# A change to a kernel

A Trainium2 kernel in raw Bass. Each change is traced through the code before it is run; then its result is given, and at the end why.

## The inputs

From the reference program:

~~~python
D_MODEL = 1024
BATCH = 1
SEQ = 1024
DEPTH = 1
DEC_BATCH = 8
DEC_SEQ = 8
PAST_LEN = 4096
PAGE_SIZE = 128
N_HEADS = 8
KV_HEADS = 2
HPG = N_HEADS // KV_HEADS
HEAD_DIM = 64
ATT_W = N_HEADS * HEAD_DIM
KV_W = KV_HEADS * HEAD_DIM
N_BRANCH = 3
L_CMP = 32
L_SEL = 64
CMP_PER_SEL = L_SEL // L_CMP
N_SEL = 16
N_FORCED = 3
N_TOP = N_SEL - N_FORCED
WINDOW = 512
Q_BLK = 128
SCALE = HEAD_DIM ** -0.5
ROT_DIM = HEAD_DIM // 4
ROPE_THETA = 500000.0
POOL_WINDOWS = (2, 4, 8, 16)
POOL_GROUPS = len(POOL_WINDOWS)
POOL_W = D_MODEL - ATT_W
POOL_GC = POOL_W // POOL_GROUPS
POOL_HIST = max(POOL_WINDOWS) - 1
MIX_W = ATT_W + POOL_W
OFF_KVC = ATT_W
OFF_KVS = OFF_KVC + 2 * KV_W
OFF_KVW = OFF_KVS + 2 * KV_W
OFF_GATE = OFF_KVW + 2 * KV_W
OFF_POOL = OFF_GATE + N_HEADS * N_BRANCH
IN_W = OFF_POOL + POOL_W
D_FF = -(-8 * D_MODEL // (3 * 256)) * 256
EPS = 1e-6
NEG = -1e30
kernel_name = 'nsa_pool_parallel_hybrid_step'
_drawn_inputs = setup_inputs
def setup_inputs(seed: int = 0) -> dict:
    key = jax.random.key(seed)
    ks = jax.random.split(key, 24)
    n_pages = PAST_LEN // PAGE_SIZE
    n_pool = (5 * DEC_BATCH * n_pages + 3) // 4
    win_buf = min(WINDOW, PAST_LEN)
    nrm = jax.random.normal
    f32 = jnp.float32
    page_table = jax.random.permutation(ks[7], n_pool)[:DEC_BATCH * n_pages]
    page_table = page_table.reshape(DEC_BATCH, n_pages).astype(jnp.int32)
    return {
        'x_prompt': nrm(ks[0], (BATCH, SEQ, D_MODEL), f32),
        'x_sample': nrm(ks[1], (DEC_BATCH, DEC_SEQ, D_MODEL), f32),
        'cache_kv_cmp': nrm(ks[2], (DEPTH, n_pool, PAGE_SIZE, 2, KV_HEADS, HEAD_DIM), f32),
        'cache_kv_sel': nrm(ks[3], (DEPTH, n_pool, PAGE_SIZE, 2, KV_HEADS, HEAD_DIM), f32),
        'cache_kv_win': nrm(ks[4], (DEPTH, DEC_BATCH, win_buf, 2, KV_HEADS, HEAD_DIM), f32),
        'state_pool': nrm(ks[5], (DEPTH, DEC_BATCH, POOL_HIST, POOL_W), f32),
        'page_table': page_table,
        'g_pre_mix': 1.0 + 0.1 * nrm(ks[8], (DEPTH, D_MODEL), f32),
        'g_post_mix': 1.0 + 0.1 * nrm(ks[9], (DEPTH, D_MODEL), f32),
        'g_pre_ffn': 1.0 + 0.1 * nrm(ks[10], (DEPTH, D_MODEL), f32),
        'g_post_ffn': 1.0 + 0.1 * nrm(ks[11], (DEPTH, D_MODEL), f32),
        'w_in': nrm(ks[12], (DEPTH, D_MODEL, IN_W), f32) * D_MODEL ** -0.5,
        'cmp_pos': (1.0 + 0.1 * nrm(ks[13], (DEPTH, L_CMP, 2, HEAD_DIM), f32)) / L_CMP,
        'w_cmp': nrm(ks[14], (DEPTH, 2, HEAD_DIM, HEAD_DIM), f32) * HEAD_DIM ** -0.5,
        'w_pool': nrm(ks[15], (DEPTH, POOL_GROUPS, POOL_GC, POOL_GC), f32) * POOL_GC ** -0.5,
        'pool_scale': 1.0 + 0.1 * nrm(ks[16], (DEPTH, POOL_W), f32),
        'w_out': nrm(ks[17], (DEPTH, MIX_W, D_MODEL), f32) * MIX_W ** -0.5,
        'w_gate': nrm(ks[18], (DEPTH, D_MODEL, D_FF), f32) * D_MODEL ** -0.5,
        'w_up': nrm(ks[19], (DEPTH, D_MODEL, D_FF), f32) * D_MODEL ** -0.5,
        'w_down': nrm(ks[20], (DEPTH, D_FF, D_MODEL), f32) * D_FF ** -0.5,
    }
def setup_inputs(seed=0):
    import zlib
    import numpy as np
    out = dict(_drawn_inputs(seed))
    spreads = {}
    factors = {'cmp_pos': 7.414}
    for name, (base, spread) in spreads.items():
        noise = np.random.default_rng([zlib.crc32(name.encode()), seed]).standard_normal(out[name].shape)
        drawn = base * np.exp(spread * noise) if base else spread * noise
        out[name] = __import__('jax').numpy.asarray(drawn.astype(out[name].dtype))
    for name, factor in factors.items():
        out[name] = (out[name] * factor).astype(out[name].dtype)
    return out
~~~

## The kernel

This version passes the check below. Parts that the changes do not touch are left out, as marked.

~~~python
from contextlib import ExitStack
import concourse.bass as bass
from concourse import mybir
F32 = mybir.dt.float32
F16 = mybir.dt.float16
I32 = mybir.dt.int32
U32 = mybir.dt.uint32
ALU = mybir.AluOpType
ACT = mybir.ActivationFunctionType
AX = mybir.AxisListType.X
P = 128
D = 1024
KD = D // P
SEQ = 1024
NT = SEQ // P
SB, ST = 8, 8
NS = SB * ST
TOK = SEQ + NS
TILES = NT + 1
PAST = 4096
# ... lines 21 to 23 left out
H, G, HPG, HD = 8, 2, 4, 64
ATT = H * HD
KV = G * HD
KVR = 2 * KV
LC, LS = 32, 64
WIN = 512
# ... lines 30 to 36 left out
ZKV = 3 * KVR + NGATE
# ... lines 38 to 40 left out
NEG = -1e30
SCALE = HD ** -0.5
WS = 32.0
ROT = 16
# ... lines 45 to 47 left out
RAW = 4
CONST = {}
_n = 0
# ... lines 51 to 57 stand in the diff
NEARLY = CONST["win_mask"][0]
def constants():
    import numpy as np
    c = np.zeros((P, NCONST), np.float32)
    def put(name, a):
        o, w = CONST[name]
        a = np.asarray(a, np.float32)
        c[:a.shape[0], o:o + w] = a.reshape(a.shape[0], w)
# ... lines 66 to 83 left out
    rg, rj, rt = r // 32, r // 8 % 4, r % 8
# ... lines 85 to 88 left out
    put("head_mask", np.repeat((rg * 4 + rj)[:, None] == np.arange(H)[None, :], 3, axis=1))
    put("cmp_off", (p % 4)[:, None] * NCH + np.arange(NCH)[None, :])
# ... lines 91 to 101 stand in the diff
    def __init__(self, eng, sem):
        self.eng, self.sem, self.base, self.n = eng, sem, 0, 0
    def __call__(self, ins):
        ins.then_inc(self.sem, 1)
        self.n += 1
        self.eng.wait_ge(self.sem, self.base + self.n)
    def loop(self, count, per):
        start = self.base + self.n
        return start, start + count * per
    def at(self, base):
        self.base, self.n = base, 0
def program(nc, a, out):
    ctx = ExitStack()
    with ctx:
        sem_names = {}
        def sem(name):
            if name not in sem_names:
                sem_names[name] = ctx.enter_context(nc.semaphore(name))
            return sem_names[name]
        arena = ctx.enter_context(nc.sbuf_tensor("arena", [P, 52400], F32))
        psum = ctx.enter_context(nc.psum_tensor("psum", [P, 8, 512], F32))
# ... lines 123 to 146 left out
        z_all = keep(TILES, ZKV)
# ... lines 148 to 153 left out
        after_tokens = keep.at
# ... lines 155 to 171 left out
        assert tokens_at + IN_SLOTS * INW <= summ_at
        raw_in = [arena[:, tokens_at + k * INW:tokens_at + (k + 1) * INW] for k in range(IN_SLOTS)]
# ... lines 174 to 192 stand in the diff
        hist = rs(PW)
        prod_p = rs(NT, KVR)
# ... lines 195 to 218 left out
        neg_m = rp(4)
        row_sum = rp(4)
# ... lines 221 to 249 stand in the diff
        ident = const("ident")
        rope_tab = const("rope").rearrange("p (t r) -> p t r", t=TILES)
# ... lines 252 to 267 left out
        pe_due = sem("pe_due")
# ... lines 269 to 273 left out
        def bank(b):
            return psum[:, b, :]
# ... lines 276 to 390 left out
        def setup_dve(dve, step, rotate):
# ... lines 392 to 482 left out
            step(nc.vector.memset(sel_mask, 0.0))
# ... lines 484 to 489 stand in the diff
            step(nc.vector.reciprocal(cmp_sum, cmp_sum))
# ... lines 491 to 496 left out
            for i in range(NT):
                dve.wait_ge(pc_applied, i + 1)
                for g in range(G):
                    c = i * H + g * HPG
                    ins = nc.vector.tensor_tensor(mixT[:, 0:HPG, i * P + g * HD:i * P + (g + 1) * HD],
                                                  bank(i)[:, g * 256:(g + 1) * 256].rearrange("p (j d) -> p j d", j=HPG),
                                                  cmp_sum[:, c:c + HPG].unsqueeze(2).broadcast_to([P, HPG, HD]), ALU.mult)
# ... lines 504 to 511 stand in the diff
            pool.wait_ge(setup_pe_done, 3)
            fix = const("pool_fix").rearrange("p (k h) -> p k h", k=4)
            for k in range(4):
                src = uT[:, k, :]
                for n in range(k + 1):
                    d = 1 << n
                    dst = pool_a[n % 2]
                    step(nc.gpsimd.tensor_tensor(dst[:, 2 * d - 1:PCOL], src[:, 2 * d - 1:PCOL], src[:, d - 1:PCOL - d], ALU.add))
                    src = dst
# ... lines 521 to 524 left out
        y_done, y_saved = sem("y_done"), sem("y_saved")
# ... lines 526 to 544 left out
        s_done, m_ready, p_ready, t_done, pv_done, o_used, q_ready = (sem(n) for n in (
            "s_done", "m_ready", "p_ready", "t_done", "pv_done", "o_used", "q_ready"))
        pT_saved = [sem(f"pT_saved{x}") for x in range(2)]
        NPASS = 0
# ... lines 549 to 592 left out
        def every_pass(eng, step_of, chain=None):
# ... lines 594 to 625 left out
            def turn(qt, j, p, n):
                x = p % 2
                y, half, _ = qt.group(j, p, n)
                if n == 0:
                    pe.wait_ge(p_ready, qt.count(j, p) + 3)
                pe.wait_ge(pT_saved[y], half + 1)
                for m, block in enumerate(qt.groups[p][n]):
                    ins = pe.transpose(bank(4 + y)[:, m * P:(m + 1) * P], probs[x][:, block[4]:block[4] + P], ident)
                ins.then_inc(t_done, 1)
# ... lines 635 to 700 left out
            def soften(qt, j, p, turned):
                x = p % 2
                if turned is not None:
                    act.wait_ge(t_done, turned)
                act.wait_ge(m_ready, qt.count(j, p) + 1)
                for u, (kind, g) in enumerate(qt.passes[p]):
                    n = qt.keys[kind][1] * P
                    S = psum[:, 2 * x:2 * x + 2, :].rearrange("p a n -> p (a n)")[:, u * 512:u * 512 + n]
                    ins = nc.scalar.activation(probs[x][:, u * 512:u * 512 + n], S, ACT.Exp, bias=neg_m[:, 2 * x + u:2 * x + u + 1],
                                               accum_out=row_sum[:, 2 * x + u:2 * x + u + 1])
                ins.then_inc(p_ready, 1)
# ... lines 712 to 728 left out
        def prompt_dve(dve, step):
# ... lines 730 to 747 left out
            def weights(qt, j, p):
# ... lines 749 to 757 left out
            def mix(qt, j, p):
                x = p % 2
                dve.wait_ge(pv_done, qt.count(j, p) + 1)
                dve.wait_ge(o_used, qt.count(j, p) + 2)
                for u, (_, g) in enumerate(qt.passes[p]):
                    head = mixT[:, bass.ds(j, 1), qt.i * P + g * HD:qt.i * P + (g + 1) * HD].rearrange("p a d -> p (a d)")
                    ins = nc.vector.scalar_tensor_tensor(head, bank(6 + x)[:, u * HD:(u + 1) * HD], coef[:, 2 * x + u:2 * x + u + 1],
                                                         head, ALU.mult, ALU.add)
                ins.then_inc(o_used, 1)
# ... lines 767 to 782 left out
            first = q_tiles[0]
# ... lines 784 to 786 left out
            every_pass(dve, step_of, step)
# ... lines 788 to 1027 stand in the diff
        h2T = parts(rf(KD * TOK), KD)
        fT = arena[:, h2T_at:h2T_at + KD * TOK].rearrange("p (k n) -> p k n", k=KD)
# ... lines 1030 to 1035 left out
        rt = Region(after_tokens + KD * TOK)
        w_out = parts(rt(KD * D), KD)
# ... lines 1038 to 1062 left out
        mix_ready, o_done, o_std, x1_done, x1_std, xn_ready, h2_turned, h2_ready = (sem(n) for n in (
# ... lines 1064 to 1066 left out
        act_mixed, act_high = sem("act_mixed"), sem("act_high")
        gu_loaded, gu_done, silu_done, act_ready = sem("gu_loaded"), sem("gu_done"), sem("silu_done"), sem("act_ready")
        down_loaded, down_done, down_saved = sem("down_loaded"), sem("down_done"), sem("down_saved")
# ... lines 1070 to 1142 left out
        def ffn_pe(pe):
# ... lines 1144 to 1156 left out
            def turn(t, s):
                n = rows_of(t)
                pe.wait_ge(xn_ready, t + 1)
                if isinstance(t, int) and t:
                    pe.wait_ge(h2_read, t)
                for k in range(KD):
                    ins = pe.transpose(bank(4 + k // 4)[:, k % 4 * P:k % 4 * P + n], xn[s][0:n, k * P:(k + 1) * P], ident[0:n, 0:n])
                ins.then_inc(h2_turned, 1)
# ... lines 1165 to 1193 left out
            with pe.Fori(0, KD // 2) as m:
                for s in range(2):
                    pe.wait_ge(down_split, m * 2 + s + 1)
                    for c, (c0, c1) in enumerate(TC):
                        pe.wait_ge(down_saved, m * 6 + (3 * s + c + 1))
                        product(bank(3 * s + c), d_parts[s], actT, FT, c0, c1).then_inc(down_done, 1)
# ... lines 1200 to 1213 left out
            turn_back(NT, 0)
        def ffn_act(act):
# ... lines 1216 to 1223 stand in the diff
            def rms(src, s, n, junk, col, done, step, eps="eps"):
                step(nc.scalar.activation(junk, src, ACT.Square, accum_out=col(0)))
                nc.scalar.activation(col(1), col(0), ACT.Sqrt, scale=1.0 / D, bias=const(eps)[0:n]).then_inc(done, 1)
            step = Chain(act, sem("act_norm_step"))
            def norms(t, s):
                n = rows_of(t)
                act.wait_ge(o_done, t + 3)
# ... lines 1231 to 1234 left out
            def high(t, s):
                n = rows_of(t)
                act.wait_ge(h2_read, t + 1)
                nc.scalar.activation(h2T[0][:, :, bass.ds(t * P, n)], h2_f[s][:, :, 0:n], ACT.Copy).then_inc(h2_high, 1)
# ... lines 1239 to 1245 left out
            start, end = step.loop(7, 2)
# ... lines 1247 to 1260 left out
            def gate(f, s):
                for c, (c0, c1) in enumerate(TC):
                    act.wait_ge(gu_done, f * 3 + (c + 1))
                    act.wait_ge(act_ready, f * 3 + (c + 1))
                    nc.scalar.activation(silu_out[c][:, 0:c1 - c0], bank(2 * c)[:, 0:c1 - c0], ACT.Silu, scale=1.0 / WS).then_inc(silu_done, 1)
                    act.wait_ge(act_mixed, f * 3 + (c + 4))
                    nc.scalar.activation(actT[0][:, bass.ds(f, 1), c0:c1].rearrange("p a n -> p (a n)"),
                                         silu_out[c][:, 0:c1 - c0], ACT.Copy).then_inc(act_high, 1)
# ... lines 1269 to 1281 left out
            def down(k, s):
                for c, (c0, c1) in enumerate(TC):
                    act.wait_ge(down_done, k * 3 + (c + 1))
                    nc.scalar.activation(fT[:, bass.ds(k, 1), c0:c1].rearrange("p a n -> p (a n)"),
                                         bank(3 * s + c)[:, 0:c1 - c0], ACT.Copy, scale=1.0 / WS).then_inc(down_saved, 1)
# ... lines 1287 to 1298 left out
            start, end = step.loop(NT, 1)
# ... lines 1300 to 1304 left out
            norm_f(NT, 0)
        def ffn_dve(dve, step):
# ... lines 1307 to 1313 stand in the diff
            def wide(s, n):
                return psum[0:n, 2 * s:2 * s + 2, :].rearrange("p a n -> p (a n)")
            def x1_of(t, n):
                return x1[0:n, t, :] if isinstance(t, int) else x1[0:n, bass.ds(t, 1), :].rearrange("p a d -> p (a d)")
            def residual(t, s, loads):
# ... lines 1319 to 1324 left out
                nc.vector.tensor_tensor(x1_of(t, n), x1_of(t, n), x_res[s][0:n, :], ALU.add).then_inc(x1_done, 1)
            def normed(t, s):
# ... lines 1327 to 1330 left out
                nc.vector.tensor_scalar(xn[s][0:n, :], x1_of(t, n), c(3), None, ALU.mult).then_inc(xn_ready, 1)
# ... lines 1332 to 1389 left out
            def finish(t, s, stores):
# ... lines 1391 to 1396 left out
                nc.vector.tensor_tensor(y_slot[s][0:n, :], y_slot[s][0:n, :], x1_of(t, n), ALU.add).then_inc(y_ready, 1)
            start, end = step.loop(NT, 2)
# ... lines 1399 to 1403 left out
            finish(NT, 0, 16 * (NT // 2 + 1))
        block = ctx.enter_context(nc.Block())
# ... lines 1406 to 1413 stand in the diff
            ptab = a["page_table"].rearrange("b j -> j b")
# ... lines 1415 to 1421 left out
            sp.dma_start(cmp_pos, a["cmp_pos"].rearrange("o l c d -> o (l c) d").broadcast_to([P, 2 * LC, HD])).then_inc(misc_loaded, 16)
# ... lines 1423 to 1429 left out
            sp.dma_start(win_out[:, 0:WIN - ST, :], new_win[:, ST:WIN, :]).then_inc(stored, 16)
            pool_out = out["pool_sample"].rearrange("l b h c -> (l b) h c")
            pool_in = a["state_pool"].rearrange("l b h c -> (l b) h c")
            sp.dma_start(pool_out[:, 0:HIST - ST, :], pool_in[:, ST:HIST, :]).then_inc(stored, 16)
# ... lines 1434 to 1449 left out
            for name, c0 in (("kv_cmp", 0), ("kv_sel", KVR)):
                dst = out[name + "_prompt"].rearrange("l b (t p) k g d -> p (l b t) (k g d)", p=P)
                sp.dma_start(dst, z_all[:, 0:NT, c0:c0 + KVR]).then_inc(stored, 16)
                dst = out[name + "_sample"].rearrange("l b t k g d -> (l b t) (k g d)")
# ... lines 1454 to 1646 left out
            def turn(t, s):
                pe.wait_ge(x_scaled, t + 1)
                for k in range(KD):
                    ins = pe.transpose(xT_ps[:, k, :], x_slot[s][:, k * P:(k + 1) * P], ident)
                ins.then_inc(xT_done, 1)
# ... lines 1652 to 1716 left out
~~~

## The check

Each version is built for the chip and then run in the instruction-level simulator with its race detector on. The run must end, and the outputs must be finite and agree with the reference within bounds. A version can fail by a data race, a semaphore race, a deadlock, NaN or inf, wrong values, a read of memory that it has not written, or a refusal by the build. The simulator fills memory that was never written with NaN and refuses most reads of bytes that still belong to an earlier tile.

## Change 1, to the kernel above

~~~diff
--- before.py
+++ after.py
@@ -51,7 +51,7 @@
 for _name, _w in (("ident", 128), ("rope", TILES * 2 * ROT), ("rope_cmp", 2 * ROT), ("causal", 128),
                   ("far", 128), ("cmp_mask", NT * NC_P), ("place", 60), ("jsum", 64), ("pool_fix", 4 * HIST),
                   ("head_mask", NGATE), ("cmp_off", NCH), ("sel_off", 2), ("eps", 1), ("eps_ws", 1),
-                  ("win_mask", WIN), ("new_mask", SB * NS), ("gate_pick", SB * NS)):
+                  ("win_mask", WIN // 2), ("new_mask", SB * NS), ("gate_pick", SB * NS)):
     CONST[_name] = (_n, _w)
     _n += _w
 NCONST = _n
@@ -91,11 +91,13 @@
     put("sel_off", (p % 4)[:, None] * 2 + np.arange(2)[None, :])
     put("eps", np.full((P, 1), EPS))
     put("eps_ws", np.full((P, 1), EPS * WS * WS))
-    tok = (np.arange(P)[None, :] * 4 + np.arange(4)[:, None]).reshape(-1)
-    put("win_mask", np.where(tok[None, :] > rt[:, None], 0.0, NEG))
+    row, half = p % NS, p // NS
+    rt2 = row % 8
+    tok = np.arange(P)[None, None, :] * 4 + 2 * half[:, None, None] + np.arange(2)[None, :, None]
+    put("win_mask", np.where(tok > rt2[:, None, None], 0.0, NEG))
     kb, kt = r // 8, r % 8
     b = np.arange(SB)
-    put("new_mask", np.where((kb[None, None, :] == b[None, :, None]) & (kt[None, None, :] <= rt[:, None, None]), 0.0, NEG))
+    put("new_mask", np.where((kb[None, None, :] == b[None, :, None]) & (kt[None, None, :] <= rt2[:, None, None]), 0.0, NEG))
     put("gate_pick", ((r // 8)[:, None, None] == b[None, :, None]) & ((r % 8)[:, None, None] == rt[None, None, :]))
     return c
 class Chain:
@@ -174,19 +176,21 @@
         r2 = Region(after_tokens)
         mixT = r2(KD, TOK)
         late = r2(NCONST - NEARLY)
+        scores_at = r2.at - CONST["gate_pick"][1]
         w_pool = r2(4, P)
         w_cmp = r2(2, P)
         ckT_p = r2(G, NC_P)
         cv_p = r2(KV)
         ckT_s = r2(SB, P)
+        assert scores_at + PAST // 2 + NS + WIN // 2 <= r2.at
         cv_s = r2(SB, KV)
         p_cmp = r2(SB, P)
         sel_mask = r2(SB, P)
         q_bd = r2(SB, NS)
         g_mix = r2(SB, 3)
-        v_new = r2(2, KV)
+        v_new = r2(2, KV + 1)
         kT_new = r2(2, NS)
-        raw_sel = [r2(LC, KVR), None]
+        raw_sel = [r2(LC, KVR)]
         work_at = r2.at
         rs = Region(work_at - LC * KVR)
         pos_rep = rs(2, HD)
@@ -221,29 +225,26 @@
         coef = rp(4)
         pool_a = [summ.rearrange("p b r -> p (b r)")[:, 0:PCOL], rp(PCOL)]
         rq = Region(tokens_at)
-        raw_sel[1] = rq(LC, KVR)
-        s_all = rq(PAST + 2 * NS + WIN)
-        kT_cur = [rq(4 * P) for _ in range(2)]
-        pT_s = [rq(8, NS) for _ in range(2)]
+        raw_sel += [rq(LC, KVR) for _ in range(2)]
+        S_W = PAST // 2 + NS + WIN // 2
+        s_all = [Region(scores_at)(S_W), rq(S_W)]
         raw_win = [rq(4, KVR) for _ in range(2)]
         assert rq.at <= after_tokens
-        rows_b = rq.at
-        assert rows_b + 3 * D <= after_tokens
         rq = Region(work_at)
-        q_s = [rq(NS) for _ in range(2)]
-        pc_s = [rq(P) for _ in range(2)]
-        c_max = rq(12)
+        kT_cur = [rq(4 * P) for _ in range(4)]
+        pT_s = [rq(4, P) for _ in range(3)]
+        c_max = rq(8)
+        top = rq(2)
+        top_other = rq(2)
         neg_s = rq(2)
-        sum_s = rq(6)
-        coef_s = rq(6)
+        coef_s = rq(4)
         o_s = rq(HD)
-        raw_out = [rq(KD - 3, D), arena[:, rows_b:rows_b + 3 * D].rearrange("p (k n) -> p k n", k=3)]
+        raw_out = raw_sel[2].rearrange("p c r -> p (c r)").rearrange("p (k n) -> p k n", k=KD)
         pt_i = ctx.enter_context(nc.sbuf_tensor("pt_i", [P, SB], I32))
         pt_f = ctx.enter_context(nc.sbuf_tensor("pt_f", [P, SB], F32))
         idx_f = ctx.enter_context(nc.sbuf_tensor("idx_f", [P, SB, NCH], F32))
         cmp_idx = ctx.enter_context(nc.sbuf_tensor("cmp_idx", [P, SB * NCH], I32))
         sel_idx = ctx.enter_context(nc.sbuf_tensor("sel_idx", [P, (SB + 1) * 2], I32))
-        sel_cur = [[ctx.enter_context(nc.sbuf_tensor(f"sel_cur{s}{h}", [P, 1], I32)) for h in range(2)] for s in range(2)]
         def const(name):
             o, w = CONST[name]
             return cst[:, o:o + w] if o < NEARLY else late[:, o - NEARLY:o - NEARLY + w]
@@ -484,6 +485,7 @@
             step(nc.vector.tensor_scalar(
                 sel_mask[0:NS, :, 2:P - 2].rearrange("p b (n c) -> p b n c", c=2),
                 cand[2][0:NS, :, 0:NCAND].unsqueeze(3).broadcast_to([NS, SB, NCAND, 2]), -0.5, NEG, ALU.is_ge, ALU.mult))
+            step(nc.vector.tensor_copy(sel_mask[NS:P], sel_mask[0:NS]))
             dve.wait_ge(pc_exp, 1)
             step(nc.vector.tensor_reduce(cmp_sum.rearrange("p (t h) -> p t h", t=NT), pc, AX, ALU.add))
             step(nc.vector.tensor_scalar(cmp_sum, cmp_sum, 1e-30, None, ALU.max))
@@ -504,8 +506,9 @@
             ins.then_inc(setup_dve_done, 1)
         def setup_pool(pool, step):
             projection_over(pool)
+            nc.gpsimd.memset(v_new[0:NS, :, 0:1], 1.0)
             for c, c0 in enumerate((KVR, 2 * KVR)):
-                nc.gpsimd.tensor_copy(v_new[0:NS, c, :], z_all[0:NS, NT, c0 + KV:c0 + 2 * KV])
+                nc.gpsimd.tensor_copy(v_new[0:NS, c, 1:KV + 1], z_all[0:NS, NT, c0 + KV:c0 + 2 * KV])
             nc.gpsimd.tensor_copy(kT_new[:, 0, :], ksT[:, SEQ:TOK])
             nc.gpsimd.tensor_copy(kT_new[:, 1, :], kwT[:, SEQ:TOK]).then_inc(new_saved, 1)
             pool.wait_ge(hist_in, 1)
@@ -788,240 +791,286 @@
             save_heads(dve, copy, 0)
         sel_rows = a["cache_kv_sel"].rearrange("l n (r c) k g d -> (l n r) (c k g d)", c=LC // 2)
         out_loaded = sem("out_loaded")
-        sel_loaded, win_loaded = [sem("sel_loaded0"), sem("sel_loaded1")], [sem("win_loaded0"), sem("win_loaded1")]
-        sel_cur_ready, sel_due, rows_ready = sem("sel_cur_ready"), sem("sel_due"), sem("rows_ready")
-        k_turned, kT_ready, chunk_done, chunk_saved = sem("k_turned"), sem("kT_ready"), sem("chunk_done"), sem("chunk_saved")
-        top_ready, w_ready, pt_done, sample_pv, sample_mixed, o_turned, sample_saved = (sem(n) for n in (
-            "top_ready", "w_ready", "pt_done", "sample_pv", "sample_mixed", "o_turned", "sample_saved"))
+        sel_loaded = [sem(f"sel_loaded{s}") for s in range(3)]
+        win_loaded = [sem("win_loaded0"), sem("win_loaded1")]
+        ones_set, k_turned, kT_ready, chunk_done, chunk_saved = (sem(n) for n in ("ones_set", "k_turned", "kT_ready", "chunk_done", "chunk_saved"))
+        top_ready, w_ready, pt_done, values_done, sample_mixed, o_turned, sample_saved = (sem(n) for n in (
+            "top_ready", "w_ready", "pt_done", "values_done", "sample_mixed", "o_turned", "sample_saved"))
         pt_saved = [sem(f"pt_saved{x}") for x in range(2)]
-        NKC = PAST // 512
-        NEW_AT, WIN_AT = PAST, PAST + 2 * NS
-        PARTS = [(0, 1024), (1024, 2048), (2048, 3072), (3072, PAST + NS), (PAST + NS, PAST + 2 * NS + WIN)]
+        NEW_AT, WIN_AT = PAST // 2, PAST // 2 + NS
+        NPAIR = 4
+        TURNS = [0, 4, 1, 5, 2, 6, 3, 7, 8]
+        def saved_group(n):
+            b, q = divmod(n, 5)
+            return (pt_saved[0], 3 * b + q // 2 + 1) if q % 2 == 0 else (pt_saved[1], 2 * b + q // 2 + 1)
         def tokens_over(eng):
             eng.wait_ge(y_done, 4)
             eng.wait_ge(stored, 16 * n_token_stores[0])
         def sample_sp(sp):
             win_rows = a["cache_kv_win"].rearrange("l b (p r) k g d -> (l b) p r (k g d)", r=4)
             tokens_over(sp)
-            for s in range(2):
-                sp.dma_start(raw_win[s], win_rows[s]).then_inc(win_loaded[s], 16)
-            sp.wait_ge(o_used, NPASS + 2)
-            sp.wait_ge(q_ready, NT * HPG + 1)
-            sp.wait_ge(y_saved, 4)
+            for b in range(SB):
+                if b >= 2:
+                    sp.wait_ge(values_done, 5 * (b - 1))
+                sp.dma_start(raw_win[b % 2], win_rows[b]).then_inc(win_loaded[b % 2], 16)
             for g in range(G):
-                sp.dma_start(raw_out[0][g * HD:(g + 1) * HD, 0:4, :],
+                sp.dma_start(raw_out[g * HD:(g + 1) * HD, 0:4, :],
                              a["w_out"][0, g * HPG * HD:(g + 1) * HPG * HD, :].rearrange("(j d) n -> d j n", d=HD)).then_inc(out_loaded, 16)
             pool_rows = a["w_out"][0, ATT:ATT + PW, :].rearrange("(k p) n -> p k n", p=P)
-            sp.dma_start(raw_out[0][:, 4:5, :], pool_rows[:, 0:1, :]).then_inc(out_loaded, 16)
-            sp.dma_start(raw_out[1], pool_rows[:, 1:4, :]).then_inc(out_loaded, 16)
-            with sp.Fori(0, SB // 2 - 1) as m:
-                for s in range(2):
-                    sp.wait_ge(sample_pv, m * 2 + s + 1)
-                    sp.dma_start(raw_win[s], win_rows[m * 2 + s + 2]).then_inc(win_loaded[s], 16)
+            sp.dma_start(raw_out[:, 4:KD, :], pool_rows).then_inc(out_loaded, 16)
         def sample_pool(pool):
-            def load(b, s):
+            def load(b):
+                if b >= 3:
+                    pool.wait_ge(values_done, 5 * (b - 2))
                 for h in range(2):
-                    nc.gpsimd.tensor_copy(sel_cur[s][h][:], sel_idx[:, bass.ds(b * 2 + h, 1)]).then_inc(sel_cur_ready, 1)
-                pool.wait_ge(sel_cur_ready, b * 2 + 2)
-                pool.sem_inc(sel_due, 1)
-                for h in range(2):
-                    nc.gpsimd.indirect_dma_start(raw_sel[s][:, h * LC // 2:(h + 1) * LC // 2, :].rearrange("p c r -> p (c r)"), None,
-                                                 sel_rows, bass.IndirectOffsetOnAxis(ap=sel_cur[s][h][:], axis=0)).then_inc(sel_loaded[s], 16)
-            def rows(b, s):
-                nc.gpsimd.tensor_copy(q_s[s], q_bd[:, bass.ds(b, 1), :].rearrange("p a n -> p (a n)"))
-                nc.gpsimd.tensor_copy(pc_s[s][0:NS], p_cmp[0:NS, bass.ds(b, 1), :].rearrange("p a n -> p (a n)")).then_inc(rows_ready, 1)
-            prompt_pool(pool, lambda: load(0, 0))
+                    nc.gpsimd.indirect_dma_start(raw_sel[b % 3][:, h * LC // 2:(h + 1) * LC // 2, :].rearrange("p c r -> p (c r)"), None, sel_rows,
+                                                 bass.IndirectOffsetOnAxis(ap=sel_idx[:, 2 * b + h:2 * b + h + 1], axis=0)).then_inc(sel_loaded[b % 3], 16)
+            def ones(b):
+                pool.wait_ge(k_turned, 9 * b + 9)
+                nc.gpsimd.memset(raw_sel[b % 3][:, :, KV - 1:KV], 1.0)
+                nc.gpsimd.memset(raw_win[b % 2][:, :, KV - 1:KV], 1.0).then_inc(ones_set, 1)
+            prompt_pool(pool, lambda: load(0))
             tokens_over(pool)
-            pool.wait_ge(o_used, NPASS + 2)
-            for s in range(2):
-                rows(s, s)
-            load(1, 1)
-            with pool.Fori(0, SB // 2 - 1) as m:
-                for s in range(2):
-                    b = m * 2 + s
-                    pool.wait_ge(sample_pv, b + 1)
-                    load(b + 2, s)
-                    nc.gpsimd.tensor_copy(q_s[s], q_bd[:, bass.ds(b + 2, 1), :].rearrange("p a n -> p (a n)"))
-                    nc.gpsimd.tensor_copy(pc_s[s][0:NS], p_cmp[0:NS, bass.ds(b + 2, 1), :].rearrange("p a n -> p (a n)")).then_inc(rows_ready, 1)
-        def pt_group(m, s, q):
-            k = 5 * s + q
-            return k % 2, m * 5 + k // 2, m * 10 + k
+            load(1)
+            load(2)
+            ones(0)
+            for b in range(1, SB):
+                ones(b)
+                if b + 2 < SB:
+                    load(b + 2)
         def sample_pe(pe):
             pe.wait_ge(y_saved, 4)
             pe.wait_ge(new_saved, 1)
+            def turn_k(b, i):
+                n = 9 * b + i
+                c = TURNS[i]
+                if n >= 2:
+                    pe.wait_ge(kT_ready, n - 1)
+                if i == 0:
+                    pe.wait_ge(sel_loaded[b % 3], 32 * (b // 3 + 1))
+                if c == 8:
+                    pe.wait_ge(win_loaded[b % 2], 16 * (b // 2 + 1))
+                for r in range(4):
+                    src = raw_win[b % 2][:, r, 0:KV] if c == 8 else raw_sel[b % 3][:, 4 * c + r, 0:KV]
+                    ins = pe.transpose(bank(4 + n % 2)[:, r * P:(r + 1) * P], src, ident)
+                ins.then_inc(k_turned, 1)
+            def scores(b, q):
+                n = 5 * b + q
+                if n >= 2:
+                    pe.wait_ge(chunk_saved, n - 1)
+                B = bank(n % 2)
+                if q < NPAIR:
+                    pe.wait_ge(kT_ready, 9 * b + 2 * q + 2)
+                    for h in range(2):
+                        ins = pe.matmul(B[h * NS:(h + 1) * NS, :], q_bd[:, b, :], kT_cur[(2 * q + h) % 4], start=True, stop=True)
+                else:
+                    pe.wait_ge(kT_ready, 9 * b + 9)
+                    for h in range(2):
+                        pe.matmul(B[h * NS:(h + 1) * NS, 0:WIN // 2], q_bd[:, b, :], kT_cur[0][:, h * WIN // 2:(h + 1) * WIN // 2], start=True, stop=True)
+                    for h in range(2):
+                        ins = pe.matmul(B[h * NS:(h + 1) * NS, WIN // 2:WIN // 2 + NS], q_bd[:, b, :], kT_new[:, h, :], start=True, stop=True)
+                ins.then_inc(chunk_done, 1)
             def turn_out(b):
-                pe.wait_ge(sample_mixed, b + 2)
-                pe.sem_inc(pe_due, 1)
+                pe.wait_ge(sample_mixed, b + 1)
+                if b:
+                    pe.wait_ge(sample_saved, b)
                 pe.transpose(bank(7)[0:HD, 0:NS], o_s[0:NS, :], ident[0:NS, 0:NS]).then_inc(o_turned, 1)
-            def sample(m, s, first=False):
-                b = m * 2 + s
-                pe.wait_ge(rows_ready, b + 1)
-                pe.wait_ge(sel_loaded[s], m * 32 + 32)
-                def turn(c):
-                    x = (s + c) % 2
-                    pe.wait_ge(kT_ready, m * 18 + (9 * s + c + 1))
-                    if c == NKC:
-                        pe.wait_ge(win_loaded[s], m * 16 + 16)
-                    src = raw_win[s] if c == NKC else raw_sel[s][:, 4 * c:4 * c + 4, :]
-                    for r in range(4):
-                        ins = pe.transpose(bank(4 + x)[:, r * P:(r + 1) * P], src[:, r, 0:KV], ident)
-                    ins.then_inc(k_turned, 1)
-                def scores(c):
-                    y = c % 2
-                    pe.wait_ge(chunk_saved, m * 20 + (10 * s + c + 1))
-                    if c <= NKC:
-                        pe.wait_ge(kT_ready, m * 18 + (9 * s + c + 3))
-                        pe.matmul(bank(y)[0:NS, :], q_s[s], kT_cur[(s + c) % 2], start=True, stop=True).then_inc(chunk_done, 1)
-                    else:
-                        pe.matmul(bank(y)[0:NS, 0:2 * NS], q_s[s], kT_new.rearrange("p c n -> p (c n)"), start=True, stop=True).then_inc(chunk_done, 1)
-                for c in range(NKC + 1):
-                    turn(c)
-                    if c == 1 and not first:
-                        turn_out(b - 1)
-                    if c:
-                        scores(c - 1)
-                scores(NKC)
-                scores(NKC + 1)
-                def turn_p(q):
-                    x, half, _ = pt_group(m, s, q)
-                    pe.wait_ge(w_ready, m * 10 + (5 * s + q + 1))
-                    pe.wait_ge(pt_saved[x], half + 1)
-                    pe.sem_inc(pe_due, 1)
-                    B = bank(2 + x)
-                    if q < 4:
-                        for r in range(8):
-                            c = q * 1024 + r * P
-                            ins = pe.transpose(B[:, r * NS:(r + 1) * NS], s_all[0:NS, c:c + P], ident[0:NS, 0:NS])
-                    else:
-                        for r in range(2):
-                            pe.transpose(B[0:NS, r * NS:(r + 1) * NS], s_all[0:NS, NEW_AT + r * NS:NEW_AT + (r + 1) * NS], ident[0:NS, 0:NS])
-                        for r in range(4):
-                            pe.transpose(B[:, (2 + r) * NS:(3 + r) * NS], s_all[0:NS, WIN_AT + r * P:WIN_AT + (r + 1) * P], ident[0:NS, 0:NS])
-                        ins = pe.transpose(B[:, 6 * NS:7 * NS], pc_s[s][0:NS, :], ident[0:NS, 0:NS])
-                    ins.then_inc(pt_done, 1)
-                O = bank(6)[0:NS, :]
-                def values(q):
-                    x, half, _ = pt_group(m, s, q)
-                    pe.wait_ge(pt_saved[x], half + 2)
-                    if q == 0:
-                        pe.wait_ge(sample_mixed, b + 1)
-                    pe.sem_inc(pe_due, 1)
-                    if q < 4:
-                        for r in range(8):
-                            pe.matmul(O[:, 0:KV], pT_s[x][:, r, :], raw_sel[s][:, q * 8 + r, KV:2 * KV], start=(q + r == 0), stop=False)
-                        return
-                    pe.matmul(O[:, 0:KV], pT_s[x][0:NS, 0, :], v_new[0:NS, 0, :], start=False, stop=True)
-                    pe.matmul(O[:, KV:2 * KV], pT_s[x][0:NS, 1, :], v_new[0:NS, 1, :], start=True, stop=False)
-                    for r in range(4):
-                        pe.matmul(O[:, KV:2 * KV], pT_s[x][:, 2 + r, :], raw_win[s][:, r, KV:2 * KV], start=False, stop=(r == 3))
-                    pe.matmul(O[:, 2 * KV:3 * KV], pT_s[x][:, 6, :], cv_s[:, bass.ds(b, 1), :].rearrange("p a n -> p (a n)"),
-                              start=True, stop=True).then_inc(sample_pv, 1)
+            def all_scores(b):
+                for i in range(4):
+                    turn_k(b, i)
+                scores(b, 0)
+                turn_k(b, 4)
+                turn_k(b, 5)
+                scores(b, 1)
+                if b >= 2:
+                    turn_out(b - 2)
+                turn_k(b, 6)
+                turn_k(b, 7)
+                scores(b, 2)
+                turn_k(b, 8)
+                scores(b, 3)
+                scores(b, 4)
+            def turn_p(b, q):
+                n = 5 * b + q
+                if n >= 2:
+                    pe.wait_ge(*saved_group(n - 2))
+                pe.wait_ge(w_ready, n + 1)
+                B = bank(2 + n % 2)
+                src = s_all[b % 2]
+                if q < 4:
+                    for k in range(4):
+                        c = (4 * q + k) * P
+                        ins = pe.transpose(B[:, k * P:(k + 1) * P], src[:, c:c + P], ident)
+                else:
+                    for k in range(2):
+                        pe.transpose(B[:, k * P:(k + 1) * P], src[:, WIN_AT + k * P:WIN_AT + (k + 1) * P], ident)
+                    pe.transpose(B[:, 2 * P:2 * P + NS], p_cmp[0:NS, b, :], ident[0:NS, 0:NS])
+                    ins = pe.transpose(B[0:NS, 2 * P + NS:3 * P + NS], src[:, NEW_AT:NEW_AT + NS], ident)
+                ins.then_inc(pt_done, 1)
+            O = bank(6)[0:NS, :]
+            def values(b, q):
+                n = 5 * b + q
+                pe.wait_ge(*saved_group(n))
+                if q == 0:
+                    pe.wait_ge(ones_set, b + 1)
+                    if b:
+                        pe.wait_ge(sample_mixed, b)
+                weights = pT_s[n % 3]
+                if q < 4:
+                    for k in range(4):
+                        for h in range(2):
+                            ins = pe.matmul(O[:, 0:KV + 1], weights[:, k, h * NS:(h + 1) * NS], raw_sel[b % 3][:, 16 * h + 4 * q + k, KV - 1:2 * KV],
+                                            start=(q + k + h == 0), stop=False)
+                    ins.then_inc(values_done, 1)
+                    return
+                flat = weights.rearrange("p k n -> p (k n)")
+                new_at = 2 * P + NS
+                pe.matmul(O[:, 0:KV + 1], flat[0:NS, new_at:new_at + NS], v_new[0:NS, 0, :], start=False, stop=True)
+                for k in range(2):
+                    for h in range(2):
+                        pe.matmul(O[:, KV + 1:2 * KV + 2], weights[:, k, h * NS:(h + 1) * NS], raw_win[b % 2][:, 2 * h + k, KV - 1:2 * KV],
+                                  start=(k + h == 0), stop=False)
+                pe.matmul(O[:, KV + 1:2 * KV + 2], flat[0:NS, new_at + NS:new_at + 2 * NS], v_new[0:NS, 1, :], start=False, stop=True)
+                pe.matmul(O[:, 2 * KV + 2:3 * KV + 2], flat[:, 2 * P:2 * P + NS], cv_s[:, b, :], start=True, stop=True).then_inc(values_done, 1)
+            def all_values(b):
+                turn_p(b, 0)
+                turn_p(b, 1)
                 for q in range(5):
-                    turn_p(q)
-                    if q:
-                        values(q - 1)
-                values(4)
-            sample(0, 0, first=True)
-            with pe.Fori(0, SB // 2 - 1) as m:
-                sample(m, 1)
-                sample(m + 1, 0)
-            sample(SB // 2 - 1, 1)
+                    values(b, q)
+                    if q + 2 < 5:
+                        turn_p(b, q + 2)
+            all_scores(0)
+            for b in range(1, SB):
+                all_scores(b)
+                all_values(b - 1)
+            turn_out(SB - 2)
+            all_values(SB - 1)
             turn_out(SB - 1)
-        def save_p(eng, copy, x, m, s):
-            for q in range(5):
-                if pt_group(0, s, q)[0] != x:
-                    continue
-                eng.wait_ge(pt_done, pt_group(m, s, q)[2] + 1)
-                flat = pT_s[x].rearrange("p r n -> p (r n)")
-                if q < 4:
-                    ins = copy(flat, bank(2 + x))
-                else:
-                    copy(flat[0:NS, 0:2 * NS], bank(2 + x)[0:NS, 0:2 * NS])
-                    ins = copy(flat[:, 2 * NS:7 * NS], bank(2 + x)[:, 2 * NS:7 * NS])
-                ins.then_inc(pt_saved[x], 1)
+        def save_p(eng, copy, b, q):
+            n = 5 * b + q
+            eng.wait_ge(pt_done, n + 1)
+            if n >= 3:
+                eng.wait_ge(values_done, n - 2)
+            flat = pT_s[n % 3].rearrange("p k n -> p (k n)")
+            B = bank(2 + n % 2)
+            if q < 4:
+                ins = copy(flat, B)
+            else:
+                c = 2 * P + NS
+                copy(flat[:, 0:c], B[:, 0:c])
+                ins = copy(flat[0:NS, c:c + P], B[0:NS, c:c + P])
+            ins.then_inc(pt_saved[q % 2], 1)
         def sample_act(act):
             copy = lambda o, x: nc.scalar.activation(o, x, ACT.Copy)
             tokens_over(act)
-            with act.Fori(0, SB // 2) as m:
-                for s in range(2):
-                    b = m * 2 + s
-                    for c in range(NKC + 1):
-                        x = (s + c) % 2
-                        act.wait_ge(k_turned, m * 18 + (9 * s + c + 1))
-                        copy(kT_cur[x], bank(4 + x)).then_inc(kT_ready, 1)
-                    act.wait_ge(top_ready, b + 1)
-                    for q, (c0, c1) in enumerate(PARTS):
-                        nc.scalar.activation(s_all[0:NS, c0:c1], s_all[0:NS, c0:c1], ACT.Exp, bias=neg_s[0:NS, q // 4:q // 4 + 1],
-                                             accum_out=sum_s[0:NS, q:q + 1]).then_inc(w_ready, 1)
-                    save_p(act, copy, 1, m, s)
+            def save_k(b, i):
+                n = 9 * b + i
+                act.wait_ge(k_turned, n + 1)
+                freed = 5 * b if i < 4 else 5 * b + (3 if i == 8 else (i - 4) // 2 + 1)
+                if freed:
+                    act.wait_ge(chunk_done, freed)
+                copy(kT_cur[i % 4], bank(4 + n % 2)).then_inc(kT_ready, 1)
+            def soften(b):
+                act.wait_ge(top_ready, b + 1)
+                S = s_all[b % 2]
+                for q in range(NPAIR):
+                    part = S[:, q * 512:(q + 1) * 512]
+                    nc.scalar.activation(part, part, ACT.Exp, bias=neg_s[:, 0:1]).then_inc(w_ready, 1)
+                part = S[:, WIN_AT:WIN_AT + WIN // 2]
+                nc.scalar.activation(part, part, ACT.Exp, bias=neg_s[:, 1:2])
+                for h in range(2):
+                    r = slice(h * NS, (h + 1) * NS)
+                    part = S[r, NEW_AT:NEW_AT + NS]
+                    ins = nc.scalar.activation(part, part, ACT.Exp, bias=neg_s[r, h:h + 1])
+                ins.then_inc(w_ready, 1)
+            for b in range(SB):
+                for i in range(9):
+                    save_k(b, i)
+                if b:
+                    for q in (0, 2, 4):
+                        save_p(act, copy, b - 1, q)
+                soften(b)
+            for q in (0, 2, 4):
+                save_p(act, copy, SB - 1, q)
         def sample_dve(dve, step):
             tokens_over(dve)
             dve.wait_ge(late_loaded, 16)
-            per = (NKC + 2) + 8
-            start, end = step.loop(SB, per)
             def save_out(b):
                 dve.wait_ge(o_turned, b + 1)
                 for h in range(2):
-                    ins = nc.vector.tensor_copy(mixT[h * HD:(h + 1) * HD, 0:4, bass.ds(b * ST + SEQ, ST)],
+                    ins = nc.vector.tensor_copy(mixT[h * HD:(h + 1) * HD, 0:4, SEQ + b * ST:SEQ + (b + 1) * ST],
                                                 bank(7)[0:HD, h * 32:(h + 1) * 32].rearrange("p (k t) -> p k t", k=4))
                 ins.then_inc(sample_saved, 1)
-            def sample(m, s, first=False):
-                b = m * 2 + s
-                if not first:
-                    save_out(b - 1)
-                step.at(start + b * per)
-                for c in range(NKC + 2):
-                    dve.wait_ge(chunk_done, m * 20 + (10 * s + c + 1))
-                    B = bank(c % 2)[0:NS, :]
-                    if c < NKC:
-                        dst = s_all[0:NS, c * 512:(c + 1) * 512]
-                        mask = sel_mask[0:NS, bass.ds(b, 1), :].broadcast_to([NS, 4, P])
-                        ins = nc.vector.tensor_tensor(dst.rearrange("p (r n) -> p r n", r=4), B.rearrange("p (r n) -> p r n", r=4), mask, ALU.add)
-                    elif c == NKC:
-                        dst = s_all[0:NS, WIN_AT:WIN_AT + WIN]
-                        ins = nc.vector.tensor_tensor(dst, B, const("win_mask")[0:NS], ALU.add)
-                    else:
-                        dst = s_all[0:NS, NEW_AT:NEW_AT + 2 * NS]
-                        mask = const("new_mask")[0:NS].rearrange("p (b n) -> p b n", b=SB)[:, bass.ds(b, 1), :].broadcast_to([NS, 2, NS])
-                        ins = nc.vector.tensor_tensor(dst.rearrange("p (r n) -> p r n", r=2), B[:, 0:2 * NS].rearrange("p (r n) -> p r n", r=2), mask, ALU.add)
-                    ins.then_inc(chunk_saved, 1)
-                    dve.wait_ge(chunk_saved, m * 20 + (10 * s + c + 3))
-                    if c <= NKC:
-                        step(nc.vector.tensor_reduce(c_max[0:NS, c:c + 1], dst, AX, ALU.max))
-                    else:
-                        step(nc.vector.tensor_reduce(c_max[0:NS, 9:11], dst.rearrange("p (r n) -> p r n", r=2), AX, ALU.max))
-                step(nc.vector.tensor_tensor(c_max[0:NS, 7:8], c_max[0:NS, 7:8], c_max[0:NS, 9:10], ALU.max))
-                step(nc.vector.tensor_tensor(c_max[0:NS, 10:11], c_max[0:NS, 10:11], c_max[0:NS, 8:9], ALU.max))
-                step(nc.vector.tensor_reduce(neg_s[0:NS, 0:1], c_max[0:NS, 0:8], AX, ALU.max, negate=True))
-                nc.vector.tensor_scalar(neg_s[0:NS, 1:2], c_max[0:NS, 10:11], -1.0, None, ALU.mult).then_inc(top_ready, 1)
-                save_p(dve, nc.vector.tensor_copy, 0, m, s)
-                dve.wait_ge(sample_pv, b + 1)
-                step(nc.vector.tensor_reduce(sum_s[0:NS, 5:6], sum_s[0:NS, 0:4], AX, ALU.add))
-                step(nc.vector.reciprocal(coef_s[0:NS, 0:2], sum_s[0:NS, 4:6]))
-                gate = lambda r: g_mix[0:NS, bass.ds(b, 1), r:r + 1].rearrange("p a n -> p (a n)")
-                nc.vector.tensor_tensor(coef_s[0:NS, 2:3], coef_s[0:NS, 0:1], gate(2), ALU.mult)
-                nc.vector.tensor_copy(coef_s[0:NS, 4:5], gate(0))
-                step(nc.vector.tensor_tensor(coef_s[0:NS, 3:4], coef_s[0:NS, 1:2], gate(1), ALU.mult))
+            def masked(b):
+                S = s_all[b % 2]
+                if b >= 2:
+                    dve.wait_ge(pt_done, 5 * (b - 1))
+                for q in range(NPAIR):
+                    n = 5 * b + q
+                    dve.wait_ge(chunk_done, n + 1)
+                    dst = S[:, q * 512:(q + 1) * 512]
+                    nc.vector.tensor_tensor(dst.rearrange("p (r n) -> p r n", r=4), bank(n % 2).rearrange("p (r n) -> p r n", r=4),
+                                            sel_mask[:, b, :].unsqueeze(1).broadcast_to([P, 4, P]), ALU.add).then_inc(chunk_saved, 1)
+                    dve.wait_ge(chunk_saved, n + 1)
+                    step(nc.vector.tensor_reduce(c_max[:, q:q + 1], dst, AX, ALU.max))
+                n = 5 * b + NPAIR
+                dve.wait_ge(chunk_done, n + 1)
+                win, new = S[:, WIN_AT:WIN_AT + WIN // 2], S[:, NEW_AT:NEW_AT + NS]
+                mask = const("new_mask").rearrange("p (b n) -> p b n", b=SB)[:, b, :]
+                step(nc.vector.tensor_tensor(win, bank(n % 2)[:, 0:WIN // 2], const("win_mask"), ALU.add))
+                nc.vector.tensor_tensor(new, bank(n % 2)[:, WIN // 2:WIN // 2 + NS], mask, ALU.add).then_inc(chunk_saved, 1)
+                dve.wait_ge(chunk_saved, n + 1)
+            def highest(b):
+                S = s_all[b % 2]
+                if b:
+                    dve.wait_ge(w_ready, 5 * b)
+                step(nc.vector.tensor_reduce(top[:, 0:1], c_max[:, 0:NPAIR], AX, ALU.max))
+                step(nc.vector.tensor_reduce(top[:, 1:2], S[:, WIN_AT:WIN_AT + WIN // 2], AX, ALU.max))
+                step(nc.vector.tensor_reduce(c_max[:, 4:5], S[:, NEW_AT:NEW_AT + NS], AX, ALU.max))
+                for h in range(2):
+                    r = slice(h * NS, (h + 1) * NS)
+                    ins = nc.vector.tensor_tensor(top[r, h:h + 1], top[r, h:h + 1], c_max[r, 4:5], ALU.max)
+                step(ins)
+                step(nc.vector.tensor_copy(top_other[0:NS, :], top[NS:P, :]))
+                step(nc.vector.tensor_tensor(top[0:NS, :], top[0:NS, :], top_other[0:NS, :], ALU.max))
+                step(nc.vector.tensor_scalar(neg_s[0:NS, :], top[0:NS, :], -1.0, None, ALU.mult))
+                nc.vector.tensor_copy(neg_s[NS:P, :], neg_s[0:NS, :]).then_inc(top_ready, 1)
+            def mix(b):
+                O = bank(6)
+                dve.wait_ge(values_done, 5 * b + 5)
+                if b:
+                    dve.wait_ge(o_turned, b)
+                step(nc.vector.reciprocal(coef_s[0:NS, 0:2], O[0:NS, 0:2 * (KV + 1)].rearrange("p (c n) -> p c n", c=2)[:, :, 0]))
+                step(nc.vector.tensor_tensor(coef_s[0:NS, 0:2], coef_s[0:NS, 0:2], g_mix[0:NS, b, 1:3], ALU.mult))
                 for g in range(G):
                     r = slice(32 * g, 32 * g + 32)
-                    ins = nc.vector.tensor_scalar(o_s[r, :], bank(6)[r, g * HD:(g + 1) * HD], coef_s[r, 3:4], None, ALU.mult)
+                    ins = nc.vector.tensor_scalar(o_s[r, :], O[r, 1 + g * HD:1 + (g + 1) * HD], coef_s[r, 0:1], None, ALU.mult)
                 step(ins)
                 for g in range(G):
                     r = slice(32 * g, 32 * g + 32)
-                    ins = nc.vector.scalar_tensor_tensor(o_s[r, :], bank(6)[r, KV + g * HD:KV + (g + 1) * HD], coef_s[r, 2:3], o_s[r, :], ALU.mult, ALU.add)
+                    c = KV + 2 + g * HD
+                    ins = nc.vector.scalar_tensor_tensor(o_s[r, :], O[r, c:c + HD], coef_s[r, 1:2], o_s[r, :], ALU.mult, ALU.add)
                 step(ins)
                 for g in range(G):
                     r = slice(32 * g, 32 * g + 32)
-                    ins = nc.vector.scalar_tensor_tensor(o_s[r, :], bank(6)[r, 2 * KV + g * HD:2 * KV + (g + 1) * HD], coef_s[r, 4:5], o_s[r, :], ALU.mult, ALU.add)
+                    c = 2 * KV + 2 + g * HD
+                    ins = nc.vector.scalar_tensor_tensor(o_s[r, :], O[r, c:c + HD], g_mix[r, b, 0:1], o_s[r, :], ALU.mult, ALU.add)
                 ins.then_inc(sample_mixed, 1)
-                assert step.n == per, step.n
-            sample(0, 0, first=True)
-            with dve.Fori(0, SB // 2 - 1) as m:
-                sample(m, 1)
-                sample(m + 1, 0)
-            sample(SB // 2 - 1, 1)
+            for b in range(SB):
+                masked(b)
+                if b >= 2:
+                    save_out(b - 2)
+                if b:
+                    for q in (1, 3):
+                        save_p(dve, nc.vector.tensor_copy, b - 1, q)
+                highest(b)
+                if b:
+                    mix(b - 1)
+            save_out(SB - 2)
+            for q in (1, 3):
+                save_p(dve, nc.vector.tensor_copy, SB - 1, q)
+            mix(SB - 1)
             save_out(SB - 1)
-            step.at(end)
         rf = Region(tokens_at)
         x1 = rf(TILES, D)
         h2T_at = rf.at
@@ -1216,8 +1265,8 @@
             attention_over(act)
             def wide(s, n):
                 return psum[0:n, 2 * s:2 * s + 2, :].rearrange("p a n -> p (a n)")
-            raw_out_k = lambda k: raw_out[0][:, k, :] if k < KD - 3 else raw_out[1][:, k - KD + 3, :]
-            act.wait_ge(out_loaded, 64)
+            raw_out_k = lambda k: raw_out[:, k, :]
+            act.wait_ge(out_loaded, 48)
             for k in range(KD):
                 nc.scalar.activation(w_out[0][:, k, :], raw_out_k(k), ACT.Copy, scale=WS).then_inc(out_high, 1)
             act.wait_ge(out_split, KD)
@@ -1307,7 +1356,7 @@
             attention_over(dve)
             for k in range(KD):
                 dve.wait_ge(out_high, k + 1)
-                nc.vector.scalar_tensor_tensor(w_out[1][:, k, :], raw_out[0][:, k, :] if k < KD - 3 else raw_out[1][:, k - KD + 3, :],
+                nc.vector.scalar_tensor_tensor(w_out[1][:, k, :], raw_out[:, k, :],
                                                WS, w_out[0][:, k, :], ALU.mult, ALU.subtract).then_inc(out_split, 1)
             dve.wait_ge(out_split, KD)
             dve.wait_ge(g_loaded, 16)
@@ -1406,8 +1455,7 @@
         @block.sync
         def _(sp):
             for free, n in ((kT_saved, 1), (uT_saved, 1), (z_saved, 1), (u_stored, 16), (p_ready, 2), (o_used, 2),
-                            (pT_saved[0], 1), (pT_saved[1], 1), (kT_ready, 2), (chunk_saved, 2), (pt_saved[0], 1),
-                            (pt_saved[1], 1), (sample_mixed, 1), (o_done, 2), (act_ready, 3), (act_mixed, 3), (down_saved, 6),
+                            (pT_saved[0], 1), (pT_saved[1], 1), (o_done, 2), (act_ready, 3), (act_mixed, 3), (down_saved, 6),
                             (f_turned, 2), (y_stored[0], 16), (y_stored[1], 16)):
                 sp.sem_inc(free, n)
             sp.dma_start(cst, a["consts"][:, 0:NEARLY]).then_inc(const_loaded, 16)
~~~

### Trace

1. The diff, in order.
- `CONST`: `win_mask` halves to 256 columns.
- `constants()`: `win_mask` and `new_mask` gain 128 rows.
- `r2`: `scores_at`, a fit assert, `v_new` one column wider per branch, `raw_sel` one slot here.
- `tokens_at` region: `raw_sel[1]`, `raw_sel[2]`, `s_all[1]`, two `raw_win`. `work_at` region: four `kT_cur`, three `pT_s`, small statistics. `raw_out` becomes a view of `raw_sel[2]`. `sel_cur` goes.
- Setup: `sel_mask` copied to rows 64 to 127; ones in `v_new`.
- Sample phase: unrolled on SP, Pool, PE, ACT and DVE, banks 0 to 7, counts without credits, `rows_ready` and two `o_used` waits gone.
- FFN: `out_loaded` 48, new `raw_out` indexing. Start credits removed for four kinds of semaphore.

2. Masks. The window column is `k*128+p`, the token `4p+2*half+k`. `turn_k` puts token r of partition p at column `r*128+p`, and half h takes columns `h*256` onward, so r = 2h+k. That matches. `new_mask` broadcasts to (128, 8, 64), 512 columns, matching its width. The `sel_mask` copy moves 64 partitions to 64 and sits after a `step`, so the source is complete.

3. Does `s_all[0]` overwrite something live? It starts at `gate_pick` (512), then `w_pool` 512, `w_cmp` 256, `ckT_p` 64 if NC_P is 32, `cv_p` 128, `ckT_s` 1024: 2496 columns against 2368 needed. `win_mask` and `new_mask` lie below it. The first write is DVE's `masked(0)`, after `chunk_done` 1, hence after PE's setup and prompt matmuls, and DVE waits `late_loaded`. `cv_s`, `p_cmp` and `g_mix` lie above. No printed sample line reads an overwritten array.

4. Token region total: 16384 + 2368 + 2048 = 20800 columns, against 20096 before. `after_tokens` is formed in omitted lines, so the assert cannot be settled here. `work_at` moves down by 254, and the new work region is about 3.7K columns, less than the 5120 of the old `raw_out[0]`.

5. Key ring. `TURNS` gives turn 2q+h the chunk q+4h, tokens `16h+4q+r`; `values` reads `16 * h + 4 * q + k`. Same tokens. Slots are i%4. At b=0, i=4 waits `chunk_done` 1, i=6 waits 2, i=8 waits 3, the consumers of slots 0, 2, 0. At b=1, i=0 waits 5. Banks 4 and 5: turn n waits `kT_ready` n-1, the copy of n-2. PE needs `kT_ready` 7 for i=8; the seventh copy needs `chunk_done` 2, issued earlier. No cycle.

6. Score banks 0 and 1: score n waits `chunk_saved` n-1, so n=2 waits for the first save. Halves write partitions 0 to 63 and 64 to 127. By the Trainium skill's PSUM page, `first_mm` clears bits only in the written quadrants and never data, so the two starts per half at q=4 keep the window scores.

7. Weights. The bank is 2+n%2, while the saver goes by q%2. At b=1, n=5 uses bank 3 and ACT, n=6 bank 2 and DVE. Does parity mix let two engines into one bank? `turn_p` n waits `saved_group(n-2)`, the last reader of that bank. For n=5 this is group 3: `pt_saved[1]` 2. Counts are 3 per batch for ACT and 2 for DVE; last n=39 gives `pt_saved[0]` 24. Slot n%3 waits `values_done` n-2. Each semaphore has one incrementing engine. Closed.

8. `turn_p(b,4)` fills columns 0 to 319 on 128 partitions and 320 to 447 on 64; `save_p` copies exactly these shapes. `v_new` column 0 is memset before `new_saved`.

9. Ones column. `ones(b)` waits `k_turned` 9b+9, so overwriting key column 127 follows all key transposes. `values(b,0)` waits `ones_set` b+1. Both values groups yield 129 columns with the sum first; `mix` reads columns 0 and 129, data from 1, 130 and 258. Width is 386 columns, one bank. Gates 1 and 2 match selected and window; gate 0 is applied directly. Groups in bank 6 are sequential.

10. Maxima. Row half 0 merges new selected keys into `top[:,0]`, half 1 merges new window keys into `top[:,1]`, then halves combine. `neg_s` is rewritten after `w_ready` 5b, all earlier exponents. In the paired h writes only the second is waited on; the Trainium skill describes VectorE as a strict FIFO, and the final wait follows both.

11. Cross-engine cycle? PE: scores 0, 1, values 0, scores 2. ACT: keys 0, soften 0, keys 1, save_p 0, soften 1. DVE: masked 0, highest 0, masked 1, save_p 0, highest 1, mix 0. PE's `turn_out(0)` in scores 2 needs `sample_mixed` 1 from mix 0, which needs `values_done` 5, issued earlier. `mix(1)` waits `o_turned` 1, then available. `save_out(0)` follows `turn_out(0)`. At the end `turn_out(6)` needs mix 6 and `sample_saved` 6 from `save_out(5)`; both sit in DVE's b=7 trip. `mix(7)` waits `o_turned` 7. It terminates.

12. Loads. `load(3)` waits `values_done` 5 for slot 0; window load 2 likewise. `sel_loaded[b%3]` reaches 32 per use. SP's last window load waited for 30, so values through b=5 are done, and b=5 is the last user of `raw_sel[2]`: the `raw_out` load is safe. It makes three DMAs, 48. `x1` and `h2T` overlap `raw_out`, but DVE reads `raw_out` and waits `out_split` KD before its later writes, and ACT waits the same.

13. Removed `o_used` wait. Before, PE started after `rows_ready`, which came after `o_used` NPASS+2. Now, as far as the printed lines show, ACT may write `kT_cur` at `work_at`, and Pool may fill token slots, while DVE finishes its last mix. Bank 6 is safe: `values(0,0)` follows `top_ready`. Banks 0 to 5 were consumed before PE passed its prompt waits. For SBUF, `coef` and `row_sum` are allocated in `rp` after omitted entries; whether they fall within `kT_cur`'s 2048 columns is not printed. Nor is the source of the gate operand in `weights`. `tokens_over` remains before the token writes. No printed line shows an overlap; the risk stays open.

14. Weighing. Counts, layouts and ring waits close. The riskiest new access is ACT's first `kT_cur` write, ordered by `k_turned` behind PE's prompt reads but not visibly behind DVE's tail. A pass is forecast, with a data race there as the main alternative and the token space assert behind it.

Verdict before the run: it passes the check (chance of passing: 66 in 100).

### Result

The version failed with a data race.

~~~text
RaceCondition: Single-core race (core 0)
WRITE(arena) without proper synchronization with prior op READ(arena) which is Pool instruction #165, but this WRITE is only synchronized with Pool instructions through #163. The current op is SDMA packets on SWDGE queue 0 (qPoolDynamic) engines 0,1,2,3,4,5,6,7,8,9,10,11,12,13,14,15 (#68 on engine 0).
Prior Instruction I-826 :  PL TensorTensor out=[dt.float32@arena_set+49534:[[52400, 128], [1, 128]]] in=[dt.float32@arena_set:R[Pool_tmp_824][[52400, 128], [1, 128]], dt.float32@arena_set+49663:[[52400, 128], [0, 128]]] op=AluOpType.mult  update:S[q_ready]++1
Current Instruction I-839 :  PL DMACopy out=[dt.float32@arena_set+9392:[[52400, 128], [1, 4096]]] in=[dt.float32@in_cache_kv_sel_set:[[4096, 2560], [1, 4096]], dt.int32@sel_idx_set+4:[[18, 128], [1, 1]], R[Pool_last_index_837]] queue=qPoolDynamic mode=Copy oob_is_err=True cce_op=AluOpType.bypass single_packet=False ant_dge_precooked=False  update:S[sel_loaded2]+=16
~~~

## Trying a fix

Pool's `TensorTensor` #165 is still reading a source in `arena` when Pool's own indirect DMA writes column 9392, and that write is ordered only behind #163. `sel_idx` offset 4 is 2*2+0, so the DMA is `load(2)`, h=0, into `raw_sel[2]`. #165 increments `q_ready`, so it likely builds the last query in the left-out `prompt_pool`. A DMA's packets do not follow a compute instruction merely by issue order. Change 1 removed `pool.wait_ge(o_used, NPASS + 2)`, and SP's waits for it and for `q_ready` at `NT * HPG + 1`. `rows_ready`, which put PE and hence ACT behind both, went too. A repair must order every sample writer after the last query and the last mix. `tokens_over` serves SP, Pool, ACT and DVE, so it also covers ACT's `kT_cur` and `pT_s`.

~~~diff
--- before.py
+++ after.py
@@ -806,4 +806,6 @@
         def tokens_over(eng):
             eng.wait_ge(y_done, 4)
+            eng.wait_ge(q_ready, NT * HPG + 1)
+            eng.wait_ge(o_used, NPASS + 2)
             eng.wait_ge(stored, 16 * n_token_stores[0])
         def sample_sp(sp):
~~~

The DMA is now issued after #165 has completed, and ACT's first write at `work_at` comes after DVE's last prompt mix. Both counts are those the passing kernel waited for; `o_used` keeps its two credits, and `q_ready` had none. Both are raised by prompt work alone, so no cycle is expected. The remaining risk is a second fault that the early stop hid in the unrolled sample phase or where the FFN reuses `raw_out`. Chance of passing: 69 in 100.

The patched version passed the check.

The pass confirms that the two waits in `tokens_over` end the race in the simulator; it was not run on a chip. Neither line was tested alone. The `q_ready` line orders the DMA behind #165 if its count includes #165's increment. The need of the `o_used` line is unproven, so "must order every sample writer" says too much. "is still reading" says too much: the message shows a missing wait. That #165 builds the last query, and that prompt work alone raises both counts, are guesses at left-out lines.

## Why change 1 failed

The deciding rule, from the message and the Trainium skill's GPSIMD page, is that a Pool instruction's completion does not hold back the next.

Before the change, the columns that now begin `raw_sel[2]` began `s_all`. DVE wrote them after `chunk_done`, behind `rows_ready`, which Pool copies raised after `pool.wait_ge(o_used, NPASS + 2)`.

The trace in hindsight. Step 13 went wrong. It noted that "Pool may fill token slots, while DVE finishes its last mix", then relied on "`tokens_over` remains before the token writes". That assumed `y_done` and `stored` cover every reader of the region, and it considered DVE as the late reader, never Pool's own last `q_ready` product.

Step 12 visited `load(3)` and the window loads but not `load(1)` and `load(2)`, the two that have no `values_done` wait and target the token region.

The diff showed two clues: a Pool-issued gather now lands where DVE used to write `s_all`, and `sp.wait_ge(q_ready, NT * HPG + 1)` is deleted while `q_ready` appears in no new wait. The trace listed "`rows_ready` and two `o_used` waits gone" and missed the `q_ready` removal. That wait stood on SP's queue; among the waits deleted from Pool's own queue are `pool.wait_ge(o_used, NPASS + 2)`, ahead of `load(1, 1)`, and `pool.wait_ge(sel_cur_ready, b * 2 + 2)`, inside `load` ahead of its gathers.

Step 14 was wrong to rank ACT's first `kT_cur` write as the riskiest new access: the message named Pool's gather, and not that write. The patched version orders it, since `sample_act` calls `tokens_over`, which now waits `o_used`.

To carry over. When a change moves a Pool-issued DMA's destination into reused SBUF or deletes waits before it, check that Pool's own earlier compute accesses of those bytes, reads and writes, are ordered before the DMA by a semaphore wait, direct or through another engine, or by an explicit drain. Program order on the Pool queue does not order them against the DMA.
